# A change to a kernel

A Trainium2 kernel in Tile for eight cores. Each change is traced through the code before it is run; then its result is given, and at the end why.

## The inputs

From the reference program:

~~~python
D_MODEL = 1024
BATCH = 1
SEQ = 256
DEPTH = 2
N_A = DEPTH // 2
N_B = DEPTH - N_A
N_HEADS = 8
HEAD_DIM = D_MODEL // (2 * N_HEADS)
V_DIM = 2 * HEAD_DIM
CONV_WIDTH = 3
N_GROUPS = 4
EXPERTS_PER_GROUP = 4
N_EXPERTS = N_GROUPS * EXPERTS_PER_GROUP
TOP_K = 2
D_EXPERT = D_MODEL // 2
Q_BLOCK = 128
EPS = 1e-6
NEG_INF = -1e30
kernel_name = "yoco_shortconv_diffattn_hmoe_adaln"
_drawn_inputs = setup_float32
def setup_float32(seed: int = 0) -> dict:
    key = jax.random.key(0)
    ks = iter(jax.random.split(key, 40))
    D = D_MODEL
    f32 = jnp.float32
    def nrm(shape, s):
        return jax.random.normal(next(ks), shape, f32) * s
    return {
        "x": nrm((BATCH, SEQ, D), 1.0),
        "c": nrm((BATCH, D), 1.0),
        "mod_w": nrm((DEPTH, D, 6 * D), 0.5 * D ** -0.5),
        "mod_b": nrm((DEPTH, 6 * D), 0.02),
        "norm_mix_g": 1.0 + nrm((DEPTH, D), 0.02),
        "norm_ffn_g": 1.0 + nrm((DEPTH, D), 0.02),
        "conv_in_w": nrm((N_A, D, 3 * D), D ** -0.5),
        "conv_w": nrm((N_A, CONV_WIDTH, D), CONV_WIDTH ** -0.5),
        "conv_b": nrm((N_A, D), 0.02),
        "conv_out_w": nrm((N_A, D, D), D ** -0.5),
        "kv_mod_w": nrm((D, 2 * D), 0.5 * D ** -0.5),
        "kv_mod_b": nrm((2 * D,), 0.02),
        "kv_norm_g": 1.0 + nrm((D,), 0.02),
        "kv_w": nrm((D, 2 * D), D ** -0.5),
        "q_w": nrm((N_B, D, D), D ** -0.5),
        "lam_q1": nrm((N_B, HEAD_DIM), 0.1),
        "lam_k1": nrm((N_B, HEAD_DIM), 0.1),
        "lam_q2": nrm((N_B, HEAD_DIM), 0.1),
        "lam_k2": nrm((N_B, HEAD_DIM), 0.1),
        "subln_g": 1.0 + nrm((N_B, V_DIM), 0.02),
        "o_w": nrm((N_B, D, D), D ** -0.5),
        "router_group_w": nrm((DEPTH, D, N_GROUPS), D ** -0.5),
        "router_group_b": nrm((DEPTH, N_GROUPS), 0.01),
        "router_exp_w": nrm((DEPTH, D, N_EXPERTS), D ** -0.5),
        "router_exp_b": nrm((DEPTH, N_EXPERTS), 0.01),
        "exp_w1": nrm((DEPTH, N_EXPERTS, D, D_EXPERT), D ** -0.5),
        "exp_w3": nrm((DEPTH, N_EXPERTS, D, D_EXPERT), D ** -0.5),
        "exp_w2": nrm((DEPTH, N_EXPERTS, D_EXPERT, D), D_EXPERT ** -0.5),
        "final_norm_g": 1.0 + nrm((D,), 0.02),
    }
def setup_float32(seed=0):
    import zlib
    import numpy as np
    out = dict(_drawn_inputs(seed))
    spreads = {}
    factors = {'norm_mix_g': 3.212,
     'norm_ffn_g': 3.769,
     'conv_b': 6.073,
     'kv_mod_b': 5.704,
     'kv_norm_g': 8.0,
     'lam_q1': 4.506,
     'lam_k1': 5.762,
     'lam_q2': 4.751,
     'lam_k2': 8.0,
     'subln_g': 7.807,
     'router_group_b': 6.49,
     'router_exp_b': 7.587,
     'final_norm_g': 2.743}
    for name, (base, spread) in spreads.items():
        noise = np.random.default_rng([zlib.crc32(name.encode()), seed]).standard_normal(out[name].shape)
        drawn = base * np.exp(spread * noise) if base else spread * noise
        out[name] = __import__('jax').numpy.asarray(drawn.astype(out[name].dtype))
    for name, factor in factors.items():
        out[name] = (out[name] * factor).astype(out[name].dtype)
    return out
def setup_inputs():
    return {k: jnp.asarray(v).astype(jnp.bfloat16) for k, v in setup_float32(0).items()}
~~~

## The kernel

This version passes the check below. Parts that the changes do not touch are left out, as marked.

~~~python
import math
from concourse import mybir
import concourse.bass as bass
ALL = ("core_a", "core_b", "hbm")
G = [list(range(8))]
BF = mybir.dt.bfloat16
F32 = mybir.dt.float32
F16 = mybir.dt.float16
ALU = mybir.AluOpType
AF = mybir.ActivationFunctionType
AX = mybir.AxisListType
EPS = 1e-6
LAMBDA_INIT = 0.8 - 0.6 * math.exp(-0.3)
CAP = 64
LIM = CAP
YS = 16.0
def input_shard_spec():
    return {
        "kv_mod_w": (None, ALL),
        "kv_mod_b": (ALL,),
        "conv_w": (None, None, ALL),
        "conv_b": (None, ALL),
        "conv_out_w": (None, None, ALL),
        "q_w": (None, None, ALL),
        "o_w": (None, None, ALL),
        "router_group_w": (None, ALL, None),
        "router_exp_w": (None, ALL, None),
    }
def kernel(tc, ins, outs):
    nc = tc.nc
    V, S, P, T = nc.vector, nc.scalar, nc.gpsimd, nc.tensor
    import contextlib
    with contextlib.ExitStack() as st:
        wp = st.enter_context(tc.sbuf_pool(name="wp", bufs=1))
        sb = st.enter_context(tc.sbuf_pool(name="sb", bufs=1))
        ps = st.enter_context(tc.psum_pool(name="ps", bufs=1))
        st.enter_context(tc.manual_schedule())
        def sbt(shape, dt, name, tag=None):
            return sb.tile(shape, dt, name=name, tag=tag or name)
        def p1(shape, dt=F32):
            return ps.tile(shape, dt, name="b1", tag="b1", bufs=8)
        x_sb = wp.tile([128, 2, 1024], BF, name="x_sb")
        c_sb = wp.tile([128, 8], BF, name="c_sb")
        parA = wp.tile([36, 128], BF, name="parA")
        parB = wp.tile([17, 128], BF, name="parB")
        mbr = wp.tile([1, 1792], BF, name="mbr")
        lam4 = wp.tile([4, 64], BF, name="lam4")
        modwa = [wp.tile([128, 8, 256], BF, name=f"modwa{l}", tag="modwa") for l in range(2)]
        modwb = [wp.tile([128, 8, 512], BF, name=f"modwb{l}", tag="modwb") for l in range(2)]
        kvmw = wp.tile([128, 8, 256], BF, name="kvmw")
        ciw = wp.tile([128, 8, 3, 128], BF, name="ciw")
        cow = wp.tile([128, 8, 128], BF, name="cow")
        w1 = [[wp.tile([128, 8, 512], BF, name=f"w1_{l}{e}") for e in range(2)] for l in range(2)]
        w3 = [[wp.tile([128, 8, 512], BF, name=f"w3_{l}{e}") for e in range(2)] for l in range(2)]
        w2 = [[wp.tile([128, 4, 1024], BF, name=f"w2_{l}{e}") for e in range(2)] for l in range(2)]
        qw = wp.tile([128, 8, 128], BF, name="qw")
        kvw = wp.tile([128, 8, 2, 128], BF, name="kvw")
        ow = wp.tile([128, 8, 128], BF, name="ow")
        nc.sync.dma_start(out=c_sb[:], in_=ins["c"][0, :].rearrange("(p k) -> p k", p=128))
        xv = ins["x"][0].rearrange("(t p) d -> p t d", p=128)
        for t in range(2):
            (S if t else nc.sync).dma_start(out=x_sb[:, t, :], in_=xv[:, t, :])
        mhalf = sbt([128, 2], F32, "mhalf")
        V.memset(mhalf[:], -0.5)
        act0 = sbt([128, 2], F32, "act0")
        S.activation(act0[:], mhalf[:], AF.Tanh, scale=0.5)
        pid = nc.partition_id()
        LAG = 3
        bulk = []
        gate = [None]
        def dep(ins_, on):
            tc.add_manual_dep(ins_.ins, on.ins.name, mybir.DependencyInfo(mybir.DependencyClass.Sync, mybir.DependencyReason.DATA), reason="load order")
        def load(out, in_):
            d = nc.sync.dma_start(out=out, in_=in_)
            if len(bulk) >= LAG:
                dep(d, bulk[-LAG])
            if gate[0] is not None:
                dep(d, gate[0])
                gate[0] = None
            bulk.append(d)
        def small(out, in_):
            nc.sync.dma_start(out=out, in_=in_)
        def rows(ap):
            return ap.rearrange("(k p) n -> p k n", p=128)
        def expert(n, l, e):
            return ins[n][l, bass.ds(e, 1)].rearrange("o k n -> (o k) n")
        def load_moda(l):
            load(modwa[l][:], ins["mod_w"][l, :, bass.ds(pid * 256, 256)].rearrange("(p k) n -> p k n", p=128))
        def load_modb(l):
            m = ins["mod_w"][l, :, bass.ds(pid * 512 + 2048, 512)].rearrange("(p k) n -> p k n", p=128)
            for h in range(2):
                load(modwb[l][:, h * 4 : (h + 1) * 4, :], m[:, h * 4 : (h + 1) * 4, :])
        def load_ciw(i, k0=0, k1=8):
            load(ciw[:, k0:k1, i, :], rows(ins["conv_in_w"][0, :, bass.ds(pid * 128 + 1024 * i, 128)])[:, k0:k1, :])
        def load_kv(i):
            load(kvw[:, :, i, :], rows(ins["kv_w"][:, bass.ds(pid * 128 + 1024 * i, 128)]))
        def load_up(l, e, pieces=range(4)):
            for i in pieces:
                t, n, h = ((w1, "exp_w1"), (w3, "exp_w3"))[i // 2] + (i % 2,)
                load(t[l][e][:, h * 4 : (h + 1) * 4, :], rows(expert(n, l, pid * 2 + e))[:, h * 4 : (h + 1) * 4, :])
        def load_down(l, e, pieces=range(2)):
            for h in pieces:
                load(w2[l][e][:, h * 2 : (h + 1) * 2, :], rows(expert("exp_w2", l, pid * 2 + e))[:, h * 2 : (h + 1) * 2, :])
        def behind(ins_):
            gate[0] = ins_
        load_moda(0)
        load_ciw(1)
        load_ciw(2, 0, 4)
        S.dma_start(out=mbr[:, 0:256], in_=ins["mod_b"][0:1, bass.ds(pid * 256, 256)])
        S.dma_start(out=parA[0:16, :], in_=ins["norm_mix_g"].rearrange("l (j p) -> (l j) p", p=128))
        R_NM, R_CW, R_CB, R_NF = 0, 16, 19, 20
        ones_f = sbt([128, 128], F32, "ones_f")
        V.memset(ones_f[:], 1.0)
        ones_b = sbt([128, 128], BF, "ones_b")
        V.memset(ones_b[:], 1.0)
        one2 = sbt([1, 2], BF, "one2")
        V.memset(one2[:], 0.0)
        V.memset(one2[:, 0:1], 1.0)
        mone = sbt([128, 2], F32, "mone")
        V.memset(mone[:], -1.0)
        slopes = sbt([128, 8], F32, "slopes")
        for h in range(8):
            V.memset(slopes[:, h : h + 1], 2.0 ** -(h + 1))
        z = sbt([128, 258], F32, "z")
        V.memset(z[:, 0:2], 0.0)
        lalls = []
        for l in range(2):
            lall = sbt([128, 9, 62], F32, f"lall{l}")
            V.memset(lall[:, 8, :], 0.0)
            V.memset(lall[:, 8, 20:21], EPS)
            V.memset(lall[:, 8, 41:42], EPS)
            lalls.append(lall)
        salls = []
        for l in range(2):
            s_ = sbt([128, 9, 2], F32, f"sall{l}")
            V.memset(s_[:, 8, :], EPS)
            salls.append(s_)
        id_f = sbt([128, 128], F32, "id_f")
        P.affine_select(out=id_f[:], in_=ones_f[:], pattern=[[-1, 128]], compare_op=ALU.is_equal, fill=0.0, base=0, channel_multiplier=1)
        tri_f = sbt([128, 128], F32, "tri_f")
        P.affine_select(out=tri_f[:], in_=ones_f[:], pattern=[[1, 128]], compare_op=ALU.is_ge, fill=0.0, base=0, channel_multiplier=-1)
        iota_i = sbt([128, CAP], mybir.dt.int32, "iota_i")
        P.iota(iota_i[:], pattern=[[1, CAP]], base=1, channel_multiplier=0)
        di = []
        for qt in range(2):
            n = 128 * (qt + 1)
            d_ = sbt([128, n], mybir.dt.int32, f"di{qt}", tag=("zc", "cg")[qt])
            P.iota(d_[:], pattern=[[1, n]], base=-128 * qt, channel_multiplier=-1)
            di.append(d_)
        P.dma_start(out=parA[16:19, :], in_=ins["conv_w"][0])
        P.dma_start(out=parA[19:20, :], in_=ins["conv_b"][:, :])
        P.dma_start(out=parA[20:36, :], in_=ins["norm_ffn_g"].rearrange("l (j p) -> (l j) p", p=128))
        rw = wp.tile([128, 2, 20], BF, name="rw")
        rb = wp.tile([128, 2, 20], BF, name="rb")
        id_b = sbt([128, 128], BF, "id_b")
        V.tensor_copy(id_b[:], id_f[:])
        id_h = sbt([128, 128], F16, "id_h")
        V.tensor_copy(id_h[:], id_f[:])
        tri_b = sbt([128, 128], BF, "tri_b")
        V.tensor_copy(tri_b[:], tri_f[:])
        iota_b = sbt([128, CAP], BF, "iota_b")
        V.tensor_copy(iota_b[:], iota_i[:])
        xsq = sbt([128, 2, 1024], BF, "xsq", tag="g1")
        xss = sbt([128, 2], F32, "xss")
        ct = sbt([128, 8], F32, "ct")
        S.activation(ct[:], c_sb[:], AF.Tanh, scale=0.5)
        S.activation(xsq[:, 0, :], x_sb[:, 0, :], AF.Square, accum_out=xss[:, 0:1])
        S.dma_start(out=mbr[:, 256:768], in_=ins["mod_b"][0:1, bass.ds(pid * 512 + 2048, 512)])
        ct2 = sbt([128, 8], F32, "ct2")
        V.tensor_scalar(ct2[:], ct[:], 0.5, 0.5, op0=ALU.mult, op1=ALU.add)
# ... lines 171 to 176 left out
        def gemv(out, parts):
            tiles = [(w, b0, j) for w, b0, n in parts for j in range(n)]
            for i, (w, b0, j) in enumerate(tiles):
                T.matmul(out[:, i, :], mbr[:, b0 + j * 128 : b0 + (j + 1) * 128], one2[:], start=i == 0, stop=False)
            for h in range(2):
                for i, (w, b0, j) in enumerate(tiles):
                    for k in range(4 * h, 4 * h + 4):
                        T.matmul(out[:, i, :], w[:, k, j * 128 : (j + 1) * 128], cact[:, k, :], start=False, stop=k == 7 and i == len(tiles) - 1)
        def gather(pairs, inside=None):
            with tc.collective(replica_groups=G, shared_outs=[o for o, _ in pairs], sems=len(pairs)) as cc:
                if inside:
                    inside()
                for (o, i), sem in zip(pairs, cc.sems):
                    inc = cc.remote_dma_broadcast_einops(o, i, remote_sem=sem, repeat="R p f -> S p R f")
                    assert inc == 16
                for (o, i), sem in zip(pairs, cc.sems):
                    cc.wait_inc(sem, 16, acquire=[o])
        def warm(n):
            if not n:
                return
            wt = p1([128, 128])
            for _ in range(n):
                T.matmul(wt[:], ones_b[:], ones_b[:], start=True, stop=True)
        warm(34)
        xms = sbt([128, 2], F32, "xms")
        V.tensor_scalar(xms[:], xss[:], 1.0 / 1024, EPS, op0=ALU.mult, op1=ALU.add)
        xr = sbt([128, 2], F32, "xr")
        mp0 = p1([128, 2, 2])
        gemv(mp0, [(modwa[0], 0, 2)])
        warm(5)
        xo = sbt([128, 2, 128], BF, "xo")
        V.tensor_copy(xo[:], x_sb[:, :, bass.ds(pid * 128, 128)])
        m0s = sbt([128, 2], F32, "m0s")
        i_m0 = V.tensor_reduce(m0s[:], mp0[:], axis=AX.X, op=ALU.add)
        m0 = sbt([128, 8, 2], F32, "m0")
        gather([(m0[:], m0s[:])], lambda: P.tensor_tensor(xr[:], xms[:], mhalf[:], op=ALU.pow))
        behind(i_m0)
        load_ciw(2, 4, 8)
        load_ciw(0)
        load_modb(0)
        small(rw[:, :, 0:4], ins["router_group_w"].rearrange("l p n -> p l n"))
        small(rw[:, :, 4:20], ins["router_exp_w"].rearrange("l p n -> p l n"))
        load(cow[:], rows(ins["conv_out_w"][0]))
        xd = sbt([128, 2, 128], F16, "xd")
        for t in range(2):
            V.tensor_scalar(xd[:, t, :], id_h[:], xr[:, t : t + 1], None, op0=ALU.mult)
        xtp = [p1([128, 2, 256]) for _ in range(4)]
        for q in range(4):
            for k in range(2):
                for t in range(2):
                    T.matmul(xtp[q][:, k, t * 128 : (t + 1) * 128], x_sb[:, t, (2 * q + k) * 128 : (2 * q + k + 1) * 128], xd[:, t, :], start=True, stop=True)
        pt = p1([128, 36], BF)
        T.transpose(pt[:], parA[:], id_b[0:36, 0:36])
        fm = sbt([128, 36], F32, "fm")
        V.tensor_copy(fm[:], pt[:])
        xop = p1([128, 256], BF)
        for t in range(2):
            T.transpose(xop[:, t * 128 : (t + 1) * 128], xo[:, t, :], id_b[:])
        m0f = m0[:].rearrange("p r j -> p (r j)").rearrange("p (v k) -> p v k", v=2)
        a0 = sbt([128, 8], F32, "a0")
        V.scalar_tensor_tensor(a0[:], m0f[:, 1, :], 1.0, fm[:, R_NM : R_NM + 8], op0=ALU.add, op1=ALU.mult)
        b0 = m0f[:, 0, :]
        warm(9)
        h0 = sbt([128, 8, 256], F16, "h0", tag="g3")
        for k in range(8):
            xk = xtp[k // 2][:, k % 2, :]
            if k in (2, 5, 7):
                S.activation(h0[:, k, :], xk, AF.Identity, bias=b0[:, k : k + 1], scale=a0[:, k : k + 1])
            else:
                V.tensor_scalar(h0[:, k, :], xk, a0[:, k : k + 1], b0[:, k : k + 1], op0=ALU.mult, op1=ALU.add)
        e16s = sbt([16, 8], BF, "e16s")
        V.tensor_add(e16s[:], id_b[0:16, 0:8], id_b[0:16, 8:16])
        e16 = sbt([16, 8, 128], BF, "e16")
        V.tensor_copy(e16[:], e16s[:].unsqueeze(2).broadcast_to([16, 8, 128]))
        slope = sbt([128, 1], F32, "slope")
        V.tensor_copy(slope[:], slopes[:, bass.ds(pid, 1)])
        alibi, dfs = [], []
        for qt in range(2):
            n = 128 * (qt + 1)
            df = sbt([128, n], F32, f"df{qt}", tag=("bv", "ex0")[qt])
            V.tensor_scalar(df[:], di[qt][:], slope[:], None, op0=ALU.mult)
            dfs.append(df)
        gown = sbt([128, 3], F32, "gown")
        for i, r in enumerate((R_NF, R_NF + 8)):
            V.tensor_copy(gown[:, i : i + 1], fm[:, bass.ds(pid + r, 1)])
        xT = sbt([128, 256], F32, "xT0", tag="x3T")
        V.tensor_copy(xT[:], xop[:])
        L1 = {}
        def late_params():
            ptb = p1([128, 17], BF)
            T.transpose(ptb[:], parB[:], id_b[0:17, 0:17])
            fmB = sbt([128, 17], F32, "fmB")
            V.tensor_copy(fmB[:], ptb[:])
            V.tensor_copy(gown[:, 2:3], fmB[:, bass.ds(pid + 9, 1)])
            gsub = sbt([128, 1], F32, "gsub")
            V.tensor_scalar(gsub[:], fmB[:, 8:9], 1.0 - LAMBDA_INIT, None, op0=ALU.mult)
            lp4 = p1([64, 4], BF)
            T.transpose(lp4[:], lam4[:], id_b[0:4, 0:4])
            lt4 = sbt([64, 4], F32, "lt4")
            V.tensor_copy(lt4[:], lp4[:])
            lt = sbt([64, 2], F32, "lt")
            V.tensor_mul(lt[:], lt4[:, 0:2], lt4[:, 2:4])
            lsp = p1([128, 2])
            T.matmul(lsp[:], ones_f[0:64, :], lt[:], start=True, stop=True)
            le = sbt([128, 2], F32, "le")
            S.activation(le[:], lsp[:], AF.Exp)
            neglam = sbt([128, 1], F32, "neglam")
            V.scalar_tensor_tensor(neglam[:], le[:, 1:2], -LAMBDA_INIT, le[:, 0:1], op0=ALU.add, op1=ALU.subtract)
            L1.update(gsub=gsub, fmB=fmB, neglam=neglam)
        up = [p1([128, 256]) for _ in range(3)]
        korder = range(8)
        for i in (1, 2, 0):
            for k in korder:
                T.matmul(up[i][:], ciw[:, k, i, :], h0[:, k, :], start=k == 0, stop=k == 7)
        cg = sbt([128, 256], F32, "cg")
        S.copy(cg[:], up[1][:])
        V.tensor_mul(z[:, 2:258], up[2][:], cg[:])
        zc = sbt([128, 256], F32, "zc")
        V.tensor_scalar(zc[:], z[:, 2:258], fm[:, R_CW + 2 : R_CW + 3], fm[:, R_CB : R_CB + 1], op0=ALU.mult, op1=ALU.add)
        V.scalar_tensor_tensor(zc[:], z[:, 1:257], fm[:, R_CW + 1 : R_CW + 2], zc[:], op0=ALU.mult, op1=ALU.add)
        V.scalar_tensor_tensor(zc[:], z[:, 0:256], fm[:, R_CW : R_CW + 1], zc[:], op0=ALU.mult, op1=ALU.add)
        ycf = sbt([128, 132], F32, "ycf")
        yc = ycf[:].bitcast(F16)
        mp0b = p1([128, 4, 2])
        gemv(mp0b, [(modwb[0], 256, 4)])
        i_yc = V.scalar_tensor_tensor(yc[:, 0:256], up[0][:], 1.0 / YS, zc[:], op0=ALU.mult, op1=ALU.mult)
        V.tensor_reduce(ycf[:, 128:132], mp0b[:], axis=AX.X, op=ALU.add)
        yaf = sbt([128, 8, 132], F32, "yaf", tag="g4")
        ya = yaf[:].bitcast(F16)
        gather([(yaf[:], ycf[:])])
        for qt, df in enumerate(dfs):
            n = 128 * (qt + 1)
            al = sbt([128, n], BF, f"al{qt}")
            P.affine_select(out=al[:], in_=df[:], pattern=[[-1, n]], compare_op=ALU.is_ge, fill=-1e30, base=128 * qt, channel_multiplier=1)
            alibi.append(al)
        behind(i_yc)
        load_up(0, 0, [0])
        small(rb[:, :, 0:4], ins["router_group_b"][:, :].partition_broadcast(128))
        small(rb[:, :, 4:20], ins["router_exp_b"][:, :].partition_broadcast(128))
        load_up(0, 0, [1, 2])
        warm(28)
        def own_columns(l, mb):
            own = sbt([128, 4], F32, f"own{l}")
            mc = sbt([128, 4, 8], F32, f"mc{l}")
            V.tensor_copy(mc[:].rearrange("p v k -> p (v k)").rearrange("p (r j) -> p r j", j=4), mb)
            V.tensor_copy(own[:], mc[:, :, bass.ds(pid, 1)].rearrange("p v o -> p (v o)"))
            L1[f"mc{l}"] = mc
            return own
        def ffn_params(l, own):
            arow = sbt([128, 1], F32, f"arow{l}")
            V.scalar_tensor_tensor(arow[:], own[:, 2:3], 1.0, gown[:, l : l + 1], op0=ALU.add, op1=ALU.mult)
            rws = sbt([128, 20], F32, f"rws{l}")
            V.tensor_scalar(rws[:], rw[:, l, :], arow[:], None, op0=ALU.mult)
            return arow, rws
        def ffn_shift(l, own):
            mc = L1[f"mc{l}"]
            def early():
                rf = rfs[l]
                cp = p1([128, 20])
                T.matmul(cp[:], own[:, 1:2].broadcast_to([128, 128]), rf[:], start=True, stop=True)
                lsb = sbt([128, 62], F32, f"lsb{l}")
                V.tensor_copy(lsb[:, 42:62], cp[:])
                return lsb
            def late(evac):
                bhl = sbt([128, 2, 8], BF, f"bhl{l}")
                V.tensor_copy(bhl[:, 0, :], mc[:, 1, :])
                V.tensor_sub(bhl[:, 1, :], mc[:, 1, :], bhl[:, 0, :])
                bp = p1([16, 128], BF)
                T.transpose(bp[:], bhl[:].rearrange("p a k -> p (a k)"), id_b[:])
                bT = sbt([16, 128], BF, f"bT{l}")
                evac()
                V.tensor_copy(bT[:], bp[:])
                return bT
            return early, late
        def project(allx, w):
            pp = p1([128, 256])
            for k in range(8):
                T.matmul(pp[:], w[:, k, :], allx[:, k, 0:256], start=k == 0, stop=k == 7)
            return pp
        def residual(pp, gate_ap, xold, name):
            xnew = sbt([128, 256], F32, name)
            V.scalar_tensor_tensor(xnew[:], pp[:], gate_ap, xold[:], op0=ALU.mult, op1=ALU.add)
            return xnew
        def overflow(l, xT, own, xall, pos, rstd, cwb):
            wu = w1[l][0], w3[l][0]
            wd = w2[l][0]
            pr = sbt([128, 2], F32, f"ov_pr{l}", tag="ov_pr")
            cwe = sbt([128, 2], F32, f"ov_cw{l}", tag="ov_cw")
            so = sbt([128, 2, CAP], F16, f"ov_so{l}", tag="ov_so")
            sx = sbt([128, 2, CAP], BF, f"ov_sx{l}", tag="ov_sx")
            tok = sbt([CAP, 8, 128], F16, f"ov_tok{l}", tag="m_hg")
            ho = sbt([128, 8, CAP], BF, f"ov_ho{l}", tag="zc")
            tho = sbt([CAP, 512], F32, f"ov_th{l}", tag="m_th")
            go = sbt([CAP, 512], F32, f"ov_go{l}", tag="m_gg")
            hido = sbt([CAP, 512], BF, f"ov_hid{l}", tag="cg")
            hidt = sbt([128, 4, CAP], BF, f"ov_hidt{l}", tag="m_sq")
            yo = sbt([CAP, 128], BF, f"ov_yo{l}", tag="ov_yo")
            sco = sbt([CAP, 256], BF, f"ov_sc{l}", tag="m_xa")
            shift = L1[f"mc{l}"][:, 1, :].unsqueeze(2).broadcast_to([128, 8, CAP])
            with tc.For_i(0, 16, 1) as e:
                for t_, n in ((wu[0], "exp_w1"), (wu[1], "exp_w3")):
                    nc.sync.dma_start(out=t_[:], in_=rows(expert(n, l, e)))
                nc.sync.dma_start(out=wd[:, :, 0:128], in_=rows(expert("exp_w2", l, e)[:, bass.ds(pid * 128, 128)]))
                V.tensor_scalar(pr[:], pos[:, :, bass.ds(e, 1)].rearrange("p t o -> p (t o)"), float(-LIM), None, op0=ALU.add)
                V.tensor_mul(cwe[:], cwb[:, :, bass.ds(e, 1)].rearrange("p t o -> p (t o)"), rstd[:])
                with tc.For_i(0, (256 - LIM + CAP - 1) // CAP, 1):
                    for t in range(2):
# ... lines 384 to 386 left out
                    for q in range(2):
# ... lines 388 to 390 left out
                        V.tensor_copy(tok[:, 4 * q : 4 * q + 4, :], tkp[:])
                    hpo = p1([128, 8, CAP], F16)
                    for k in range(8):
                        T.transpose(hpo[:, k, :], tok[:, k, :], id_h[0:CAP, 0:CAP])
                    V.tensor_tensor(ho[:], hpo[:], shift, op=ALU.add)
                    hpair = []
                    for w in wu:
                        h_ = p1([CAP, 512])
                        for k in range(8):
                            T.matmul(h_[:], ho[:, k, :], w[:, k, :], start=k == 0, stop=k == 7)
                        hpair.append(h_)
                    S.activation(tho[:], hpair[0][:], AF.Tanh, scale=0.5)
                    V.scalar_tensor_tensor(go[:], tho[:], 1.0, hpair[0][:], op0=ALU.add, op1=ALU.mult)
                    V.tensor_mul(hido[:], go[:], hpair[1][:])
                    htp = p1([128, 4, CAP], BF)
                    for j in range(4):
                        T.transpose(htp[:, j, :], hido[:, j * 128 : (j + 1) * 128], id_b[0:CAP, 0:CAP])
                    V.tensor_copy(hidt[:], htp[:])
                    yo_ = p1([CAP, 128])
# ... lines 410 to 413 left out
                    for t in range(2):
                        T.transpose(tpo[:, t * 128 : (t + 1) * 128], sx[:, t, :], id_b[:])
                    V.tensor_copy(sco[:], tpo[:])
                    opo = p1([128, 256])
                    T.matmul(opo[:], yo[:], sco[:], start=True, stop=True)
                    V.scalar_tensor_tensor(xT[:], opo[:], own[:, 3:4], xT[:], op0=ALU.mult, op1=ALU.add)
        def moe(l, xT, fp, x_loads, y_loads, before_a2a, after_a2a):
            own, arow, rws, shift_early, shift_late = fp
            sq = sbt([128, 256], BF, f"sq{l}", tag="m_sq")
            S.activation(sq[:], xT[:], AF.Square, scale=1.0 / 32)
            xa = sbt([128, 256], BF, f"xa{l}", tag="m_xa")
            V.tensor_scalar(xa[:], xT[:], arow[:], None, op0=ALU.mult)
            lsb = shift_early()
            lp = p1([128, 42])
            T.matmul(lp[:, 0:20], xT[:, 0:128], rws[:], start=True, stop=True)
            T.matmul(lp[:, 21:41], xT[:, 128:256], rws[:], start=True, stop=True)
            for t in range(2):
                T.matmul(lp[:, t * 21 + 20 : t * 21 + 21], sq[:, t * 128 : (t + 1) * 128], ones_b[:, 0:1], start=True, stop=True)
            xp = p1([128, 256], BF)
            for t in range(2):
                T.transpose(xp[:, t * 128 : (t + 1) * 128], xa[:, t * 128 : (t + 1) * 128], id_b[:])
            bT = shift_late(lambda: V.tensor_copy(lsb[:, 0:42], lp[:]))
            xb = sbt([128, 256], BF, f"xb{l}", tag="m_xb")
            i_xb = S.copy(xb[:], xp[:])
            lall = lalls[l]
            xall = sbt([128, 8, 256], BF, f"xall{l}", tag="g1")
            gather([(lall[:, 0:8, :], lsb[:]), (xall[:], xb[:])])
            behind(i_xb)
            x_loads()
            hp = [p1([128, 2, 128]) for _ in range(4)]
            for k in range(8):
                T.matmul(hp[k // 2][:, k % 2, :], bT[:], e16[:, k, :], start=k % 2 == 0, stop=False)
            warm(24)
            lg = sbt([128, 62], F32, f"lg{l}", tag="m_lg")
            V.tensor_reduce(lg[:], lall[:].rearrange("p r f -> p f r"), axis=AX.X, op=ALU.add)
            lv = lg[:, 0:42].rearrange("p (t f) -> p t f", t=2)
            rstd = sbt([128, 2], F32, f"rstd{l}", tag="m_rstd")
            P.tensor_tensor(rstd[:], lv[:, :, 20:21].rearrange("p t o -> p (t o)"), mhalf[:], op=ALU.pow)
            lo = sbt([128, 2, 20], F32, f"lo{l}", tag="m_lo")
            for t in range(2):
                V.scalar_tensor_tensor(lo[:, t, :], lv[:, t, 0:20], rstd[:, t : t + 1], lg[:, 42:62], op0=ALU.mult, op1=ALU.add)
            gmax = sbt([128, 2], F32, f"gmax{l}", tag="m_gmax")
            V.tensor_reduce(gmax[:], lo[:, :, 0:4], axis=AX.X, op=ALU.max)
            pen = sbt([128, 2, 4], F32, f"pen{l}", tag="m_pen")
            V.tensor_tensor(pen[:], lo[:, :, 0:4], gmax[:].unsqueeze(2).broadcast_to([128, 2, 4]), op=ALU.is_lt)
            em = sbt([128, 2, 16], F32, f"em{l}", tag="m_em")
            for t in range(2):
                V.scalar_tensor_tensor(
                    em[:, t, :].rearrange("p (g e) -> p g e", g=4),
                    pen[:, t, :].unsqueeze(2).broadcast_to([128, 4, 4]),
                    -1e30,
                    lo[:, t, 4:20].rearrange("p (g e) -> p g e", g=4),
# ... lines 466 to 471 left out
            mask = sbt([128, 2, 16], BF, f"mask{l}", tag="m_mask")
            V.tensor_tensor(mask[:], em[:], top[:, :, 1:2].broadcast_to([128, 2, 16]), op=ALU.is_ge)
            rk = p1([128, 2, 16])
            T.matmul(rk[:, 0, :], tri_b[:], mask[:, 0, :], start=True, stop=True)
            T.matmul(rk[:, 1, :], ones_b[:], mask[:, 0, :], start=True, stop=False)
            T.matmul(rk[:, 1, :], tri_b[:], mask[:, 1, :], start=False, stop=True)
            warm(11)
            pos = sbt([128, 2, 16], F32, f"pos{l}", tag="m_pos")
            V.tensor_mul(pos[:], rk[:], mask[:])
            most = sbt([128, 1], mybir.dt.int32, f"most{l}")
            sel = sbt([128, 2, 2, CAP], F16, f"sel{l}", tag="m_sel")
            pown = sbt([128, 2, 2], F32, f"pown{l}", tag="m_pown")
            V.tensor_copy(pown[:], pos[:, :, bass.ds(pid * 2, 2)])
            for t in range(2):
                for e in range(2):
                    V.tensor_scalar(sel[:, t, e, :], iota_b[:], pown[:, t, e : e + 1], rstd[:, t : t + 1], op0=ALU.is_equal, op1=ALU.mult)
            gd = sbt([128, 2, 4], F32, f"gd{l}", tag="m_gd")
            V.tensor_reduce(most[:], rk[:, 1, :], axis=AX.X, op=ALU.max)
            ed = sbt([128, 2, 16], F32, f"ed{l}", tag="m_ed")
            dd = sbt([128, 2], F32, f"dd{l}", tag="m_dd")
# ... lines 492 to 521 left out
            def build_sw(t):
                V.tensor_tensor(
                    sw[:, t],
                    iota_b[:].unsqueeze(1).broadcast_to([128, 16, CAP]),
                    pos[:, t, :].unsqueeze(2).broadcast_to([128, 16, CAP]),
                    op=ALU.is_equal,
                )
# ... lines 529 to 532 left out
            def up_mm(e, w):
                h_ = p1([128, 4, CAP])
                for j in range(4):
                    for k in range(8):
                        T.matmul(h_[:, j, :], w[:, k, j * 128 : (j + 1) * 128], hg[:, k, e * CAP : (e + 1) * CAP], start=k == 0, stop=k == 7)
                return h_
            def hidden(e):
                th = sbt([128, 4, CAP], F32, f"th{l}{e}", tag="m_th")
                S.activation(th[:], hh[e, 0][:], AF.Tanh, scale=0.5)
                gg = sbt([128, 4, CAP], F32, f"gg{l}{e}", tag="m_gg")
                V.scalar_tensor_tensor(gg[:], th[:], 1.0, hh[e, 0][:], op0=ALU.add, op1=ALU.mult)
                hid = sbt([128, 4, CAP], BF, f"hid{l}{e}", tag=f"m_hid{e}")
                V.tensor_mul(hid[:], gg[:], hh[e, 1][:])
                hids[e] = hid
            def combine_matrices():
                for h in range(4):
                    tp = p1([128, 2, 256], BF)
                    for r in range(2):
                        for t in range(2):
                            e = 2 * (h * 2 + r)
                            T.transpose(tp[:, r, t * 128 : (t + 1) * 128], sw[:, t, e : e + 2, :].rearrange("p e c -> p (e c)"), id_b[:])
                    (V.tensor_copy if h % 2 else S.copy)(sc[:, h * 2 : (h + 1) * 2, :], tp[:])
            def combine_weights():
                cwo = sbt([128, 2, 2], BF, f"cwo{l}", tag="m_cwo")
                V.tensor_copy(cwo[:], cwb[:, :, bass.ds(pid * 2, 2)])
                wsp = p1([128, 1])
                for e in range(2):
                    for t in range(2):
                        T.matmul(wsp[e * CAP : (e + 1) * CAP, :], sel[:, t, e, :], cwo[:, t, e : e + 1], start=t == 0, stop=t == 1)
                V.tensor_copy(ws[:], wsp[:])
            ws = sbt([128, 1], F32, f"ws{l}", tag="m_ws")
            yp = []
            def down_mm(e, js):
                if not yp:
                    yp.extend(p1([128, 256]) for _ in range(4))
                for n in range(4):
                    for j in js:
                        T.matmul(yp[n][e * CAP : (e + 1) * CAP, :], hids[e][:, j, :], w2[l][e][:, j, n * 256 : (n + 1) * 256], start=j == 0, stop=j == 3)
# ... lines 571 to 576 left out
            if l == 0:
# ... lines 578 to 581 left out
                combine_matrices()
            else:
                hh[1, 1] = up_mm(1, w3[l][1])
                hidden(1)
# ... lines 586 to 590 left out
            for n in range(4):
                dst = ys[:, 2 * n : 2 * n + 2, :].rearrange("p r f -> p (r f)")
                if n % 2:
                    i_ys = V.tensor_scalar(dst, yp[n][:], ws[:], None, op0=ALU.mult)
                else:
                    S.activation(dst, yp[n][:], AF.Copy, scale=ws[:])
            before_a2a()
            yr = sbt([128, 8, 128], BF, f"yr{l}", tag="m_yr")
            with tc.collective(replica_groups=G, shared_outs=[yr[:]], sems=1) as cc:
                inc = cc.remote_dma_broadcast_einops(yr[:], ys[:], remote_sem=cc.sems[0], rearrange="R P S F -> S P R F")
                cc.wait_inc(cc.sems[0], inc, acquire=[yr[:]])
            behind(i_ys)
            y_loads()
            n_most = nc.values_load(most[127:128, 0:1], min_val=0, max_val=256)
            with tc.If(n_most > LIM):
                overflow(l, xT, own, xall, pos, rstd, cwb)
            after_a2a()
            op_ = p1([128, 256])
            for r in range(8):
                T.matmul(op_[:], yr[:, r, :], sc[:, r, :], start=r == 0, stop=r == 7)
            xnew = sbt([128, 256], F32, f"xmoe{l}", tag="m_xmoe")
            V.scalar_tensor_tensor(xnew[:], op_[:], own[:, 3:4], xT[:], op0=ALU.mult, op1=ALU.add)
            return xnew
        rfs = []
        for l in range(2):
            rf = sbt([128, 20], F32, f"rwF{l}")
            V.tensor_copy(rf[:], rw[:, l, :])
            V.tensor_copy(lalls[l][:, 8, 42:62], rb[:, l, :])
            rfs.append(rf)
        def ffn_inputs(l, mb, allx, w, gscale, xold, name):
            own = own_columns(l, mb)
            pp = project(allx, w)
            g = own[:, 0:1]
            if gscale != 1.0:
                gs = sbt([128, 1], F32, f"gs{l}")
                V.tensor_scalar(gs[:], g, gscale, None, op0=ALU.mult)
                g = gs[:]
            arow, rws = ffn_params(l, own)
            shift_early, shift_late = ffn_shift(l, own)
            return residual(pp, g, xold, name), (own, arow, rws, shift_early, shift_late)
        xT, fp0 = ffn_inputs(0, yaf[:, :, 128:132], ya, cow, YS, xT, "x1T")
        x2f = sbt([128, 132], F32, "x2f")
        x2b = x2f[:].bitcast(BF)
        x2af = sbt([128, 8, 132], F32, "x2af", tag="g1")
        x2all = x2af[:].bitcast(BF)
        def layer1_gemv(i):
            mp1 = p1([128, 2, 2])
            gemv(mp1, [((modwa[1], 768, 2), (kvmw, 1536, 2))[i]])
            V.tensor_reduce(x2f[:, 128 + 2 * i : 130 + 2 * i], mp1[:], axis=AX.X, op=ALU.add)
        def loads_x1():
            load_up(0, 0, [3])
            load_down(0, 0)
            load_up(0, 1)
            small(parB[0:8, :], ins["kv_norm_g"].rearrange("(j p) -> j p", p=128))
            small(parB[8:9, :], ins["subln_g"][:, :])
            small(parB[9:17, :], ins["final_norm_g"].rearrange("(j p) -> j p", p=128))
            for i, n in enumerate(("lam_q1", "lam_q2", "lam_k1", "lam_k2")):
                small(lam4[i : i + 1, :], ins[n][:, :])
            small(mbr[:, 768:1024], ins["mod_b"][1:2, bass.ds(pid * 256, 256)])
            small(mbr[:, 1024:1536], ins["mod_b"][1:2, bass.ds(pid * 512 + 2048, 512)])
            small(mbr[:, 1536:1792], ins["kv_mod_b"].rearrange("(o n) -> o n", o=1))
            load_down(0, 1)
            load_moda(1)
            load(kvmw[:], ins["kv_mod_w"].rearrange("(p k) n -> p k n", p=128))
            load(qw[:], rows(ins["q_w"][0]))
        def loads_y1():
            load_kv(0)
        def after_y0():
            layer1_gemv(0)
            late_params()
            warm(20)
        xT = moe(0, xT, fp0, loads_x1, loads_y1, lambda: None, after_y0)
        def ssq_partial(xT, tag):
            sq = sbt([128, 256], BF, f"sq{tag}", tag="m_sq")
            S.activation(sq[:], xT[:], AF.Square, scale=1.0 / 32)
            sp = p1([128, 2])
            for t in range(2):
                T.matmul(sp[:, t : t + 1], sq[:, t * 128 : (t + 1) * 128], ones_b[:, 0:1], start=True, stop=True)
            s_ = sbt([128, 2], F32, f"ssp{tag}")
            V.tensor_copy(s_[:], sp[:])
            return s_
        def rstd_of(sall, tag):
            s_ = sbt([128, 2], F32, f"ssum{tag}")
            V.tensor_reduce(s_[:], sall[:].rearrange("p r f -> p f r"), axis=AX.X, op=ALU.add)
            r_ = sbt([128, 2], F32, f"rstd{tag}")
            P.tensor_tensor(r_[:], s_[:], mhalf[:], op=ALU.pow)
            return r_
        i_x2 = V.tensor_copy(x2b[:, 0:256], xT[:])
        layer1_gemv(1)
        ss2 = ssq_partial(xT, "a")
        gather([(x2af[:], x2f[:]), (salls[0][:, 0:8, :], ss2[:])])
        behind(i_x2)
        warm(26)
        load_kv(1)
        load_modb(1)
        load(ow[:], rows(ins["o_w"][0]))
        load_up(1, 0, [0, 1, 2])
        m1 = x2af[:, :, 128:132]
        m1c = sbt([128, 4, 8], F32, "m1c")
        V.tensor_copy(m1c[:, 0:2, :].rearrange("p v k -> p (v k)").rearrange("p (r j) -> p r j", j=2), m1[:, :, 0:2])
        V.tensor_copy(m1c[:, 2:4, :].rearrange("p v k -> p (v k)").rearrange("p (r j) -> p r j", j=2), m1[:, :, 2:4])
        aq = sbt([128, 8], F32, "aq")
        V.scalar_tensor_tensor(aq[:], m1c[:, 1, :], 1.0, fm[:, R_NM + 8 : R_NM + 16], op0=ALU.add, op1=ALU.mult)
        akv = sbt([128, 8], F32, "akv")
        V.scalar_tensor_tensor(akv[:], m1c[:, 3, :], 1.0, L1["fmB"][:, 0:8], op0=ALU.add, op1=ALU.mult)
        qws = sbt([128, 8, 128], BF, "qws")
        kvws = sbt([128, 8, 2, 128], BF, "kvws", tag="g5")
        def scale_v(out, w, a, k):
            V.tensor_scalar(out, w, a[:, k : k + 1], None, op0=ALU.mult)
        def scale_s(out, w, a, k):
            S.activation(out, w, AF.Copy, scale=a[:, k : k + 1])
        for k in range(8):
            scale_v(qws[:, k, :], qw[:, k, :], aq, k)
# ... lines 704 to 732 left out
        rbb = sbt([128, 256], F32, "rbb")
# ... lines 734 to 749 left out
        bv = sbt([128, 128], F32, "bv")
        sp = {}
        for qt in (1, 0):
# ... lines 753 to 756 left out
        for qt in (1, 0):
# ... lines 758 to 767 left out
        for qt in (1, 0):
# ... lines 769 to 776 left out
        def make_v(t):
            V.scalar_tensor_tensor(vv[:, t, :], vp[:, t, :], rs2[:, t : t + 1], bv[:], op0=ALU.mult, op1=ALU.add)
        make_v(0)
        aT, rc, e2, aas = {}, {}, {}, {}
        for qt in (1, 0):
# ... lines 782 to 785 left out
        def e2_of(qt):
            V.tensor_scalar(e2[qt][:], ex[qt][:, 1, :], rc[qt][:, 1:2], neglam[:], op0=ALU.mult, op1=ALU.mult)
        def aa_of(qt):
            V.scalar_tensor_tensor(aas[qt][:], ex[qt][:, 0, :], rc[qt][:, 0:1], e2[qt][:], op0=ALU.mult, op1=ALU.add)
# ... lines 790 to 796 left out
        for qt in (1, 0):
# ... lines 798 to 810 left out
        for qt in (1, 0):
# ... lines 812 to 819 left out
        on = sbt([128, 2, 128], BF, "on")
# ... lines 821 to 834 left out
        xT, fp1 = ffn_inputs(1, m1b, oall, ow, 1.0, xT, "x3T")
        def loads_x3():
            load_down(1, 0)
            load_up(1, 1, [1, 2, 3])
            load_down(1, 1)
        xT = moe(1, xT, fp1, loads_x3, lambda: None, lambda: None, lambda: warm(19))
# ... lines 841 to 857 left out
~~~

## The check

Each version is built for the chip and then run in the instruction-level simulator with its race detector on. The run must end, and the outputs must be finite and agree with the reference within bounds. A version can fail by a data race, a semaphore race, a deadlock, NaN or inf, wrong values, a read of memory that it has not written, or a refusal by the build. The simulator fills memory that was never written with NaN and refuses most reads of bytes that still belong to an earlier tile. Tile gives a tile its slot at its first write; tiles of one tag take their slots in the order in which the code first writes them, while other ready work may be reordered; a deadlock over slots is found when the kernel is built. The race detector takes semaphore waits and drains, with what follows from them, as order. Queue order serves between TensorE's matmuls and transposes, except in the row-tile case below; on another engine it does not order a compute instruction's write after an earlier compute instruction's read, whatever the distance. It also counts as data races, when nothing orders them, two engines on one PSUM bank and 32-partition quadrant, reads included; two matmuls from different row tiles of one tiling mode into one bank and quadrant; and two Pool instructions in which different Q7 cores both read or both write the same 16 partitions, the cores being counted from each operand's start partition. A wait on an engine's compute instruction covers its earlier compute instructions. Most reads of SBUF or PSUM bytes last written under another tensor's name are refused, padding included.

## Change 1, to the kernel above

~~~diff
--- before.py
+++ after.py
@@ -92,6 +92,8 @@
                 load(modwb[l][:, h * 4 : (h + 1) * 4, :], m[:, h * 4 : (h + 1) * 4, :])
         def load_ciw(i, k0=0, k1=8):
             load(ciw[:, k0:k1, i, :], rows(ins["conv_in_w"][0, :, bass.ds(pid * 128 + 1024 * i, 128)])[:, k0:k1, :])
+        def load_cow(k0, k1):
+            load(cow[:, k0:k1, :], rows(ins["conv_out_w"][0])[:, k0:k1, :])
         def load_kv(i):
             load(kvw[:, :, i, :], rows(ins["kv_w"][:, bass.ds(pid * 128 + 1024 * i, 128)]))
         def load_up(l, e, pieces=range(4)):
@@ -121,7 +123,7 @@
         slopes = sbt([128, 8], F32, "slopes")
         for h in range(8):
             V.memset(slopes[:, h : h + 1], 2.0 ** -(h + 1))
-        z = sbt([128, 258], F32, "z")
+        z = sbt([128, 258], F16, "z")
         V.memset(z[:, 0:2], 0.0)
         lalls = []
         for l in range(2):
@@ -216,15 +218,17 @@
         load_modb(0)
         small(rw[:, :, 0:4], ins["router_group_w"].rearrange("l p n -> p l n"))
         small(rw[:, :, 4:20], ins["router_exp_w"].rearrange("l p n -> p l n"))
-        load(cow[:], rows(ins["conv_out_w"][0]))
+        load_cow(0, 4)
         xd = sbt([128, 2, 128], F16, "xd")
         for t in range(2):
             V.tensor_scalar(xd[:, t, :], id_h[:], xr[:, t : t + 1], None, op0=ALU.mult)
         xtp = [p1([128, 2, 256]) for _ in range(4)]
+        xnT = sbt([128, 8, 256], F16, "xnT", tag="g2")
         for q in range(4):
             for k in range(2):
                 for t in range(2):
                     T.matmul(xtp[q][:, k, t * 128 : (t + 1) * 128], x_sb[:, t, (2 * q + k) * 128 : (2 * q + k + 1) * 128], xd[:, t, :], start=True, stop=True)
+            (S.copy if q % 2 else V.tensor_copy)(xnT[:, 2 * q : 2 * q + 2, :], xtp[q][:])
         pt = p1([128, 36], BF)
         T.transpose(pt[:], parA[:], id_b[0:36, 0:36])
         fm = sbt([128, 36], F32, "fm")
@@ -239,28 +243,15 @@
         warm(9)
         h0 = sbt([128, 8, 256], F16, "h0", tag="g3")
         for k in range(8):
-            xk = xtp[k // 2][:, k % 2, :]
-            if k in (2, 5, 7):
-                S.activation(h0[:, k, :], xk, AF.Identity, bias=b0[:, k : k + 1], scale=a0[:, k : k + 1])
+            if k in (2, 6):
+                S.activation(h0[:, k, :], xnT[:, k, :], AF.Identity, bias=b0[:, k : k + 1], scale=a0[:, k : k + 1])
             else:
-                V.tensor_scalar(h0[:, k, :], xk, a0[:, k : k + 1], b0[:, k : k + 1], op0=ALU.mult, op1=ALU.add)
-        e16s = sbt([16, 8], BF, "e16s")
-        V.tensor_add(e16s[:], id_b[0:16, 0:8], id_b[0:16, 8:16])
-        e16 = sbt([16, 8, 128], BF, "e16")
-        V.tensor_copy(e16[:], e16s[:].unsqueeze(2).broadcast_to([16, 8, 128]))
-        slope = sbt([128, 1], F32, "slope")
-        V.tensor_copy(slope[:], slopes[:, bass.ds(pid, 1)])
-        alibi, dfs = [], []
-        for qt in range(2):
-            n = 128 * (qt + 1)
-            df = sbt([128, n], F32, f"df{qt}", tag=("bv", "ex0")[qt])
-            V.tensor_scalar(df[:], di[qt][:], slope[:], None, op0=ALU.mult)
-            dfs.append(df)
-        gown = sbt([128, 3], F32, "gown")
-        for i, r in enumerate((R_NF, R_NF + 8)):
-            V.tensor_copy(gown[:, i : i + 1], fm[:, bass.ds(pid + r, 1)])
-        xT = sbt([128, 256], F32, "xT0", tag="x3T")
-        V.tensor_copy(xT[:], xop[:])
+                (P if k in (3, 7) else V).tensor_scalar(h0[:, k, :], xnT[:, k, :], a0[:, k : k + 1], b0[:, k : k + 1], op0=ALU.mult, op1=ALU.add)
+        cwd = sbt([128, 3, 128], F16, "cwd")
+        for w in range(3):
+            V.tensor_scalar(cwd[:, w, :], id_h[:], fm[:, R_CW + w : R_CW + w + 1], None, op0=ALU.mult)
+        cbs = sbt([128, 1], F32, "cbs")
+        V.tensor_scalar(cbs[:], fm[:, R_CB : R_CB + 1], 1.0 / YS, None, op0=ALU.mult)
         L1 = {}
         def late_params():
             ptb = p1([128, 17], BF)
@@ -289,32 +280,51 @@
             for k in korder:
                 T.matmul(up[i][:], ciw[:, k, i, :], h0[:, k, :], start=k == 0, stop=k == 7)
         cg = sbt([128, 256], F32, "cg")
-        S.copy(cg[:], up[1][:])
+        S.activation(cg[:], up[1][:], AF.Copy, scale=1.0 / YS)
         V.tensor_mul(z[:, 2:258], up[2][:], cg[:])
-        zc = sbt([128, 256], F32, "zc")
-        V.tensor_scalar(zc[:], z[:, 2:258], fm[:, R_CW + 2 : R_CW + 3], fm[:, R_CB : R_CB + 1], op0=ALU.mult, op1=ALU.add)
-        V.scalar_tensor_tensor(zc[:], z[:, 1:257], fm[:, R_CW + 1 : R_CW + 2], zc[:], op0=ALU.mult, op1=ALU.add)
-        V.scalar_tensor_tensor(zc[:], z[:, 0:256], fm[:, R_CW : R_CW + 1], zc[:], op0=ALU.mult, op1=ALU.add)
-        ycf = sbt([128, 132], F32, "ycf")
-        yc = ycf[:].bitcast(F16)
+        bg = sbt([128, 256], F32, "bg", tag="zc")
+        S.copy(bg[:], up[0][:])
+        fir = p1([128, 256])
+        for w in range(3):
+            T.matmul(fir[:], cwd[:, w, :], z[:, w : w + 256], start=w == 0, stop=w == 2)
+        yc = sbt([128, 256], F16, "yc")
+        i_yc = V.scalar_tensor_tensor(yc[:], fir[:], cbs[:], bg[:], op0=ALU.add, op1=ALU.mult)
         mp0b = p1([128, 4, 2])
         gemv(mp0b, [(modwb[0], 256, 4)])
-        i_yc = V.scalar_tensor_tensor(yc[:, 0:256], up[0][:], 1.0 / YS, zc[:], op0=ALU.mult, op1=ALU.mult)
-        V.tensor_reduce(ycf[:, 128:132], mp0b[:], axis=AX.X, op=ALU.add)
-        yaf = sbt([128, 8, 132], F32, "yaf", tag="g4")
-        ya = yaf[:].bitcast(F16)
-        gather([(yaf[:], ycf[:])])
+        m0b = sbt([128, 4], F32, "m0b")
+        V.tensor_reduce(m0b[:], mp0b[:], axis=AX.X, op=ALU.add)
+        ya = sbt([128, 8, 256], F16, "ya", tag="g4")
+        m0ball = sbt([128, 8, 4], F32, "m0ball")
+        gather([(ya[:], yc[:]), (m0ball[:], m0b[:])])
+        behind(i_yc)
+        load_cow(4, 8)
+        load_up(0, 0, [0])
+        small(rb[:, :, 0:4], ins["router_group_b"][:, :].partition_broadcast(128))
+        small(rb[:, :, 4:20], ins["router_exp_b"][:, :].partition_broadcast(128))
+        load_up(0, 0, [1, 2])
+        warm(40)
+        e16s = sbt([16, 8], BF, "e16s")
+        V.tensor_add(e16s[:], id_b[0:16, 0:8], id_b[0:16, 8:16])
+        e16 = sbt([16, 8, 128], BF, "e16")
+        V.tensor_copy(e16[:], e16s[:].unsqueeze(2).broadcast_to([16, 8, 128]))
+        slope = sbt([128, 1], F32, "slope")
+        V.tensor_copy(slope[:], slopes[:, bass.ds(pid, 1)])
+        alibi, dfs = [], []
+        for qt in range(2):
+            n = 128 * (qt + 1)
+            df = sbt([128, n], F32, f"df{qt}", tag=("bv", "ex0")[qt])
+            V.tensor_scalar(df[:], di[qt][:], slope[:], None, op0=ALU.mult)
+            dfs.append(df)
+        gown = sbt([128, 3], F32, "gown")
+        for i, r in enumerate((R_NF, R_NF + 8)):
+            V.tensor_copy(gown[:, i : i + 1], fm[:, bass.ds(pid + r, 1)])
+        xT = sbt([128, 256], F32, "xT0", tag="x3T")
+        V.tensor_copy(xT[:], xop[:])
         for qt, df in enumerate(dfs):
             n = 128 * (qt + 1)
             al = sbt([128, n], BF, f"al{qt}")
             P.affine_select(out=al[:], in_=df[:], pattern=[[-1, n]], compare_op=ALU.is_ge, fill=-1e30, base=128 * qt, channel_multiplier=1)
             alibi.append(al)
-        behind(i_yc)
-        load_up(0, 0, [0])
-        small(rb[:, :, 0:4], ins["router_group_b"][:, :].partition_broadcast(128))
-        small(rb[:, :, 4:20], ins["router_exp_b"][:, :].partition_broadcast(128))
-        load_up(0, 0, [1, 2])
-        warm(28)
         def own_columns(l, mb):
             own = sbt([128, 4], F32, f"own{l}")
             mc = sbt([128, 4, 8], F32, f"mc{l}")
@@ -436,6 +446,7 @@
             xb = sbt([128, 256], BF, f"xb{l}", tag="m_xb")
             i_xb = S.copy(xb[:], xp[:])
             lall = lalls[l]
+            V.tensor_copy(lall[:, 8, 42:62], rb[:, l, :])
             xall = sbt([128, 8, 256], BF, f"xall{l}", tag="g1")
             gather([(lall[:, 0:8, :], lsb[:]), (xall[:], xb[:])])
             behind(i_xb)
@@ -615,7 +626,6 @@
         for l in range(2):
             rf = sbt([128, 20], F32, f"rwF{l}")
             V.tensor_copy(rf[:], rw[:, l, :])
-            V.tensor_copy(lalls[l][:, 8, 42:62], rb[:, l, :])
             rfs.append(rf)
         def ffn_inputs(l, mb, allx, w, gscale, xold, name):
             own = own_columns(l, mb)
@@ -628,7 +638,7 @@
             arow, rws = ffn_params(l, own)
             shift_early, shift_late = ffn_shift(l, own)
             return residual(pp, g, xold, name), (own, arow, rws, shift_early, shift_late)
-        xT, fp0 = ffn_inputs(0, yaf[:, :, 128:132], ya, cow, YS, xT, "x1T")
+        xT, fp0 = ffn_inputs(0, m0ball[:], ya, cow, YS, xT, "x1T")
         x2f = sbt([128, 132], F32, "x2f")
         x2b = x2f[:].bitcast(BF)
         x2af = sbt([128, 8, 132], F32, "x2af", tag="g1")
~~~

### Trace

1. The hunks in diff order.
   - A new helper `load_cow(k0, k1)` slices `cow`, which is [128,8,128].
   - `z` goes from F32 to F16.
   - The load of `cow` becomes `load_cow(0, 4)`, with `load_cow(4, 8)` issued later.
   - `xnT` is new: F16 [128,8,256], tag "g2", filled from the four `xtp` banks.
   - `h0` now reads `xnT`, using S, V and Pool.
   - The blocks for `e16`, `slope`, `df`, `gown` and `xT0` leave this place. `cwd` and `cbs` enter.
   - `cg` is scaled by 1/YS. `bg` (tag "zc") and `fir` (one PSUM tile) replace `zc`. `yc`, `m0b`, `ya` and `m0ball` replace `ycf` and `yaf`. The gather has two pairs.
   - The removed blocks return after `warm(40)`.
   - The copy of `rb` into `lall[:, 8, 42:62]` moves into `moe`.
   - `ffn_inputs` takes `m0ball[:]`.

2. `load_cow`. The first call writes k = 0..3 and the second k = 4..7, so `project` finds all 8 blocks written. The second call carries the gate set by `behind(i_yc)`. Does that wait close a cycle? `i_yc` needs `ciw` and `h0`, whose loads stand earlier on the sync queue. `modwb[0]` is earlier too. No load behind the gate feeds `i_yc`, so this closes.

3. `z` in F16 and the filter arithmetic. `z[:, 0:2]` is set to 0 and 2..257 come from `up[2]` times `cg`. For w = 0, 1, 2 the matmul reads columns 0..255, 1..256 and 2..257, all written. A start of 2 bytes is a multiple of the element size, which is what the Trainium skill's SBUF page asks. `cwd[:, w, :]` is diagonal, so `fir` = conv(z), where z already holds 1/16. The old result was up0/16 · (conv + cb). The new one is (conv/16 + cb/16) · up0, with `cbs` = cb/16. These are equal. The added rounding is that of F16, and products of the order of tens divided by 16 are far from 65504.

4. `xnT`. Each copy reads one [128,2,256] F32 tile, 2048 bytes, which is a full bank, and writes blocks 2q and 2q+1. For q = 0 and 2 it is V, for q = 1 and 3 it is S. All 8 blocks are written before `h0` reads them. The users of tag "g2" are not printed, so its later sharing cannot be followed. `xnT` is last read by the `h0` instructions, early in the program.

5. `h0` on Pool. k = 3 and 7 read SBUF only: `xnT`, `a0`, `b0`. The old source was PSUM, which Pool cannot reach; the new one is legal. k = 2 and 6 go to S, and 0, 1, 4, 5 to V. All eight slices are covered.

6. `i_yc` has `fir` in PSUM, `bg` in SBUF and `cbs` as a pointer scalar, so there is one PSUM tensor input. `tensor_mul` into `z` has `up[2]` in PSUM and `cg` in SBUF. Both are legal.

7. PSUM. `xop` now stays live until `V.tensor_copy(xT[:], xop[:])` after `warm(40)`. First writes after it are the `warm(9)` tile, `up[1]`, `up[2]`, `up[0]`, `fir`, `mp0b` and the `warm(40)` tile: 7 tiles beside `xop`, which is 8 even if none were released. Eight banks suffice.

8. Tags "cg" and "zc". `sb` has bufs=1. `di` is built with `tag=("zc", "cg")[qt]`, so `di[0]` holds the "zc" slot and `di[1]` the "cg" slot from the `P.iota` writes onward. Who reads them last? The only printed reader is `V.tensor_scalar(df[:], di[qt][:], slope[:], ...)`.
   - Before the change, that line stood ahead of `S.copy(cg[:], up[1][:])`, so both slots were free by then.
   - After it, the line stands behind the gather and `warm(40)`.

9. Run by hand with one slot per tag.
   - S reaches `S.activation(cg[:], up[1][:], ...)`, the first write of `cg`. The "cg" slot belongs to `di[1]` until the qt = 1 `df` instruction on V has run.
   - V's next instruction after `cbs` is `V.tensor_mul(z[:, 2:258], up[2][:], cg[:])`, which waits for `cg`.
   - Behind it on V come `i_yc`, the `m0b` reduce, `e16s`, `e16`, `slope`, `df0` and `df1`.
   - So `cg` waits for `df1`, `df1` stands behind `tensor_mul`, and `tensor_mul` waits for `cg`.
   - Tag "zc" repeats it: `bg` waits for `df0`, which stands behind `i_yc`, which reads `bg`.

10. Could the order on V open the cycle? `df0` and `df1` need only `slope` (copied out of `slopes`), `di` and their own slots "bv" and "ex0", so a scheduler free to lift ready work would run them first and free both slots. The kernel, however, enters `tc.manual_schedule()`. Its `warm(n)` calls are matmuls with no data dependency, placed at exact points, and they make sense only if program order is kept. Under kept order nothing on V passes `tensor_mul`. The Trainium skill's PSUM page also gives the VectorE queue as strict FIFO, so no reordering on the chip helps either. The cycle stands, on the reading that `manual_schedule` keeps code order.

11. Remaining places. The gather sends `yc` to `ya` and `m0b` to `m0ball`, with one semaphore per pair. `own_columns` views `mc` as [p, 8, 4], which matches `m0ball`. `ya` needs 4096 bytes in "g4", below the former 4224.

12. The `lall` copy. In `moe` it writes row 8, columns 42..61. The gather fills rows 0..7, and the reduce reads all nine after both. Columns 20 and 41 keep EPS and `rb` is loaded earlier. No overlap.

13. Weighing. Arithmetic, operands and the gather close. The one fault is the moved `df` block: `di` keeps the slots that `cg` and `bg` need, while its readers were placed behind instructions that consume `cg` and `bg`. It is met when slots are assigned, before any value exists. The doubt is whether V's order is really fixed by `manual_schedule`. The forecast is a slot deadlock found by the build.

Verdict before the run: it deadlocks (chance of passing: 23 in 100).

### Result

The version deadlocked.

~~~text
concourse.bass_interp.DeadlockException: Deadlock detected!
Tile cg_391 (needed by I-392, InstActivation from kernel.py::283) is waiting for a slot of tag 'cg' (without tag= or offset=, a tile's tag is its name) of pool 'sb' (bufs=1); all of that tag's slots are held by di1_192.
If the tiles on a line above must be live at the same time, raise bufs= for their tag or give some of them another tag.
Core 0, ins I-393, InstTensorTensor from kernel.py::284 deadlocked waiting for instruction I-392, InstActivation from kernel.py::283 to complete in instruction I-393
Core 0, ins I-395, InstTensorCopy from kernel.py::286 deadlocked waiting for instruction I-392, InstActivation from kernel.py::283 to start in instruction I-395
Core 0, ins I-397, InstMatmult from kernel.py::289 deadlocked waiting for instruction I-393, InstTensorTensor from kernel.py::284 to complete in instruction I-397
Core 0, ins I-398, InstMatmult from kernel.py::289 deadlocked waiting for instruction I-393, InstTensorTensor from kernel.py::284 to complete in instruction I-398
Core 0, ins I-398, InstMatmult from kernel.py::289 deadlocked waiting for instruction I-397, InstMatmult from kernel.py::289 to start in instruction I-398
Core 0, ins I-399, InstMatmult from kernel.py::289 deadlocked waiting for instruction I-398, InstMatmult from kernel.py::289 to start in instruction I-399
Core 0, ins I-401, InstTensorScalarPtr from kernel.py::291 deadlocked waiting for instruction I-395, InstTensorCopy from kernel.py::286 to complete in instruction I-401
Core 0, ins I-401, InstTensorScalarPtr from kernel.py::291 deadlocked waiting for instruction I-399, InstMatmult from kernel.py::289 to complete in instruction I-401
Core 0, ins I-401, InstTensorScalarPtr from kernel.py::291 deadlocked waiting for instruc
~~~

## Trying a fix

Steps 8 and 9 found this fault: `cg_391` (I-392) waits for the "cg" slot of `di1_192`, and I-393 for I-392, ahead of the moved `df` reader. A repair must put both `di` tiles outside "zc" and "cg"; moving `df` back would undo the deferral.

~~~diff
--- before.py
+++ after.py
@@ -147,5 +147,5 @@
         for qt in range(2):
             n = 128 * (qt + 1)
-            d_ = sbt([128, n], mybir.dt.int32, f"di{qt}", tag=("zc", "cg")[qt])
+            d_ = sbt([128, n], mybir.dt.int32, f"di{qt}", tag=("m_th", "m_gg")[qt])
             P.iota(d_[:], pattern=[[1, n]], base=-128 * qt, channel_multiplier=-1)
             di.append(d_)
~~~

The printed users of "m_th" and "m_gg" are `th`, `gg`, `tho` and `go`, all first written after both `df` reads, so `cg` and `bg` find free slots and no cycle remains. The two `di` tiles need 512 and 1024 bytes, the new tags already hold 2048 each, so no space is added. The risk is a second fault the deadlock hid: the unprinted users of "g2", or F16 rounding in `z`. That weighs lightly. Chance of passing: 84 in 100.

The patched version passed the check.

The run confirms that the deadlock is gone and that `xnT`, `cwd` and F16 `z` pass the check; the patched version was not run on a chip. The patch cures the fault, with no order added and no part of the change given up. "A repair must put both `di` tiles outside" is too strong: other tags for `cg` and `bg` would also break the cycle. Left-out users of "m_th" and "m_gg" stayed unseen.

## Why change 1 failed

With one slot per tag, a tile's first write waits for the last reader of the tile that holds the slot, so under `tc.manual_schedule()` that reader must not stand behind an instruction on its engine that needs the new tile. The rule comes from `bufs=1`, the code and the message. In the kernel before the change both `df` lines stood ahead of the first writes of `cg` and `zc`, and that order protected them.

On a chip. The build stops while the instructions are being ordered, so no program exists and nothing reaches a chip.

The trace in hindsight. The forecast was right, by the reported cause, and step 9 decided it.

Step 2 is partly false: it puts the loads behind `h0` on the sync queue, but `parA`, `mbr[:, 0:256]` and `x_sb[:, 1, :]` are loaded from the ScalarE and GpSimd queues. None of these goes through `load`, so the gate does not hold them and the step's conclusion stands.

Step 7 counts rightly, "7 tiles beside `xop`, which is 8", but only among the tiles first written after `xop`. Four `xtp` and `pt`, also in tag "b1", come before it. Their release, before later first writes, is what frees banks; the step leaves them out.

Step 10 rested on a guess, that `tc.manual_schedule()` keeps code order on the VectorE; the deadlock bears it out. Step 4 could not follow the other users of "g2", which are not printed; the patched version passed with `xnT` in that tag. The "zc" cycle is not named in the part of the message shown; the patched version has neither cycle.

To carry over. When a block is moved later in a manually scheduled kernel, list the single-slot tags of the tiles it reads last, and check that no later tile of the same tag is first written by, or needed, directly or through other instructions, by an instruction now ahead of it on that engine.
